# A change to a kernel

A Trainium2 kernel in raw Bass. Each change is traced through the code before it is run; then its result is given, and at the end why.

## The inputs

From the reference program:

~~~python
D_MODEL = 1024
BATCH = 1
SEQ = 512
DEPTH = 2
EPS = 1e-6
N_BRANCHES = 3
POOL_WINDOWS = (2, 4, 8, 16)
POOL_GROUP = 128
POOL_WIDTH = POOL_GROUP * len(POOL_WINDOWS)
SSM_GROUP = 16
SSM_GROUPS = 32
SSM_WIDTH = SSM_GROUP * SSM_GROUPS
SSM_STATE = 64
HEAD_DIM = 64
HEADS_PER_GROUP = 4
ATTN_PATTERNS = ((128, 1), (512, 4), (2048, 16))
ATTN_HEADS = HEADS_PER_GROUP * len(ATTN_PATTERNS)
ATTN_WIDTH = ATTN_HEADS * HEAD_DIM
ATTN_OUT = HEADS_PER_GROUP * HEAD_DIM
ATTN_BLOCK = 128
ROPE_THETA = 10000.0
IN_SPLITS = (POOL_WIDTH, SSM_WIDTH, ATTN_WIDTH, ATTN_WIDTH, ATTN_WIDTH, N_BRANCHES * D_MODEL)
IN_COLS = sum(IN_SPLITS)
PEER_HEADS = 8
PEER_NKEYS = 128
PEER_EXPERTS = PEER_NKEYS * PEER_NKEYS
PEER_QDIM = 256
PEER_TOPK = 16
PEER_CHUNK = 128
kernel_name = "hybrid_pool_s5_dilated_attn_peer"
F32 = jnp.float32
~~~

The reference program's inputs, by name, type and shape:

~~~text
x: float32 [1, 512, 1024]
positions: int32 [1, 512]
norm1_g: float32 [2, 1024]
w_in: float32 [2, 1024, 6400]
pool_w: float32 [2, 4, 128, 128]
pool_scale: float32 [2, 512]
pool_proj: float32 [2, 512, 1024]
ssm_a_re: float32 [2, 32, 64]
ssm_a_im: float32 [2, 32, 64]
ssm_log_dt: float32 [2, 32]
ssm_b_re: float32 [2, 32, 64, 16]
ssm_b_im: float32 [2, 32, 64, 16]
ssm_c_re: float32 [2, 32, 16, 64]
ssm_c_im: float32 [2, 32, 16, 64]
ssm_d: float32 [2, 512]
ssm_glu: float32 [2, 512, 1024]
ssm_proj: float32 [2, 512, 1024]
attn_proj: float32 [2, 256, 1024]
w_out: float32 [2, 1024, 1024]
norm2_g: float32 [2, 1024]
peer_wq: float32 [2, 1024, 2048]
peer_k1: float32 [2, 128, 128]
peer_k2: float32 [2, 128, 128]
peer_u: float32 [2, 16384, 1024]
peer_v: float32 [2, 16384, 1024]
final_g: float32 [1024]
~~~

## The kernel

This version passes the check below. Parts that the changes do not touch are left out, as marked.

~~~python
import math
from collections import deque
from contextlib import ExitStack
import numpy as np
import concourse.bass as bass
from concourse import mybir
F32 = mybir.dt.float32
I32 = mybir.dt.int32
U32 = mybir.dt.uint32
ALU = mybir.AluOpType
ACT = mybir.ActivationFunctionType
AX = mybir.AxisListType
P = 128
L = 512
D = 1024
DEPTH = 2
KD = D // P
NT = L // P
EPS = 1e-6
N = 256
STAGES = 2 * DEPTH
CH = N // 4
POOL_WINDOWS = (2, 4, 8, 16)
PAIRS = 16
HEAD = 64
SLOTS = 4
SCALE = HEAD ** -0.5
NEG = -1e30
LOWEST = -3.0e38
HIST = 16
BLK = 8 * P
RING = 6
PH = 8
TOPK = 16
NKEYS = 128
EXPERTS = NKEYS * NKEYS
PICKS = PH * TOPK
TILES = DEPTH * NT
NU = 6
NV = 6
GROUP = 8
LAG = 12
V_AHEAD = 4
DIAGS = 4
V_G1, V_G2, V_PSCALE, V_D4, V_ARE, V_AIM, V_END = 0, 8, 16, 20, 36, 52, 68
TWO_PI_HI = 6.28125
TWO_PI_MID = 0.0019350051879882812
TWO_PI_LO = 2 * math.pi - TWO_PI_HI - TWO_PI_MID
ROUND = 1.5 * 2.0 ** 23
PI_SAFE = 3.1415925
# ... lines 51 to 53 left out
    def __init__(self, eng, sem):
        self.eng, self.sem, self.n = eng, sem, 0
    def step(self, ins):
        ins.then_inc(self.sem, 1)
        self.n += 1
    def settle(self):
        if self.n:
            self.eng.wait_ge(self.sem, self.n)
    def link(self, ins):
        self.step(ins)
        self.settle()
# ... lines 65 to 81 left out
def attention_order(u, att, fill):
    out = []
    for n, (T, h) in enumerate(att):
        out += [("att_s", u, T, h, g) for g in range(3)] + [("att_e", u, T, h)]
        if n:
            out.append(("att_o", u) + att[n - 1])
        out += fill[n]
        out += [("att_p", u, T, h, part) for part in range(att_parts(T))]
    return out + [("att_o", u) + att[-1]]
def merge_order(u, later=()):
    out = []
    for mm in range(4):
        for b in range(3):
            out += [("branch", u, mm, b), ("gate", u, mm, b)]
    return out + [("out", u, i) for i in range(4)] + list(later) + [("mean", u, 1)]
def query_order(u):
    out = [("htok", u, 0, 0), ("htok", u, 0, 1)]
    for h in range(PH):
        out += [("wq", u, h), ("score", u, h), ("top", 2 * u, h), ("settle", 2 * u, h)]
    for h in range(PH):
        out += [("top", 2 * u + 1, h), ("settle", 2 * u + 1, h)]
    return out + [("htok", u, 1, 0), ("htok", u, 1, 1)]
def stage_order(u):
    out = [("squares", u, 0), ("mean", u, 0), ("ssm_u", u, 0), ("ssm_u", u, 1)]
    out += [("inject", u)] if u % 2 else []
    out += [(kind, u, i) for kind in ("q", "k", "v") for i in range(3)]
    att = [(2 * (u % 2) + T, h) for T in range(2) for h in range(SLOTS)]
    fill = [[("ssm_x", u, 0), ("ssm_x", u, 1)], [("ssm_y", u, 0)], [("ssm_x", u, 2), ("ssm_x", u, 3)], [("ssm_y", u, 1)],
            [("pool_u", u, 0), ("pool_u", u, 1), ("windows", u)], [("glu_gate", u, 0), ("glu_val", u, 0)],
            [("glu_gate", u, 1), ("glu_val", u, 1)], [("mix", u, 0), ("mix", u, 1)]]
    return out + attention_order(u, att, fill) + merge_order(u) + query_order(u)
def att_parts(T):
    return -(-att_blocks(T) // 4)
def att_blocks(T):
    return 2 * (T + 1) + (2 if T else 1)
def att_columns(T):
    w, near = (T + 1) * P, (2 if T else 1) * P
    return ((w, near), (0, w), (w + near, w))
CHAIN = {
# ... lines 121 to 125 left out
    "settle": ("DVE", "ACT"), "angles": ("DVE", "ACT"), "masks": ("PE", "DVE"), "pa": ("DVE", "ACT"), "pb": ("DVE",), "pd": ("DVE",), "ptb": ("DVE",), "pca": ("DVE",),
    "ptab": ("DVE",), "tb": ("PE", "ACT"), "wt": ("PE", "ACT", "DVE"), "drain": ("DVE", "PE", "DVE"), "store": ("DVE",),
}
RINGED = ("mean", "ssm_u", "ssm_x", "ssm_y", "q", "k", "v", "att_s", "att_p", "att_o", "pool_u", "mix", "glu_gate", "glu_val",
          "branch", "gate", "out", "wq", "score", "htok", "tb", "wt")
def weight_of(item, part):
    kind, eng = item[0], CHAIN[item[0]][part]
    if eng == "PE":
        T = item[2] if kind in ("att_s", "att_p", "att_o") else 0
        return {"mean": (8, .45), "ssm_x": (8, .2), "ssm_y": (24, .2), "att_s": (2, .5), "att_p": (4, .25),
                "att_o": (att_blocks(T), .25), "mix": (2, .45), "glu_gate": (8, .45), "glu_val": (8, .45),
                "branch": (8 if item[-1] < 2 else 4, .45) if kind == "branch" else 0, "score": (4, .25), "htok": (4, .2),
                "tb": (4, .2), "wt": (16, .25), "masks": (2, .2), "drain": (8, .2)}.get(kind, (16, .45))
    if eng == "ACT":
        return {"squares": (4, .6), "mean": (1, .5), "ssm_u": (16, .29), "ssm_y": (16, .29), "q": (4, .6), "k": (4, .6),
                "att_e": (1, 1.0), "att_o": (1, .3), "mix": (2, .4), "out": (1, .6), "pa": (2, .3), "wt": (3, .4),
                "settle": (1, .2), "angles": (2, .5)}.get(kind, (1, .65))
    return {"mean": (9, .5), "ssm_x": (22, .42), "inject": (6, .17), "q": (3, .7), "k": (3, .7), "att_s": (1, .6),
            "att_e": (2, .2), "windows": (13, .7), "glu_val": (1, .7), "gate": (2, .7), "out": (1, .7), "top": (30, .35),
            "settle": (3, .2), "angles": (12, .5), "masks": (10, .2), "pa": (45, .2), "pb": (44, .2), "pd": (8, .7), "ptb": (18, .7), "pca": (24, .7), "ptab": (75, .3),
            "wt": (4, .25), "drain": (2, .7)}.get(kind, (1, .3))
def final_part(kind):
    return len(CHAIN[kind]) - 1
def prior(item):
    kind, u = item[0], item[1]
    end = lambda *it: (it, final_part(it[0]))
    if kind == "squares":
        return [end("drain", 2 * u - 4 + i) for i in range(2)] if u >= 2 else []
    if kind == "mean":
        return [end("squares", u, 0)] if item[2] == 0 else [end("out", u, i) for i in range(4)]
    if kind == "ssm_x":
        ready = [end("ssm_u", u, item[2] // 2)] + ([end("inject", u)] if u % 2 else [])
# ... lines 158 to 162 left out
    if kind in ("ssm_u", "q", "k", "v", "pool_u"):
# ... lines 164 to 177 left out
    if kind in ("glu_gate", "glu_val"):
# ... lines 179 to 200 left out
    if kind in ("pd", "ptab"):
        return [end("pb", u)]
    if kind in ("ptb", "pca"):
# ... lines 204 to 209 left out
def freeing_part(item):
    return {"q": 2, "k": 2, "mean": 1, "gate": 2, "out": 1, "wt": 2}.get(item[0], 1)
def whole_order():
    out = first_order()
    for u in range(1, STAGES):
        out += stage_order(u)
    return out
ORDER = whole_order()
RING_UNITS = [item for item in ORDER if item[0] in RINGED]
UNIT = {item: n for n, item in enumerate(RING_UNITS)}
def bank_holder(n):
    item = RING_UNITS[n]
    if item[0] == "branch":
        return ("gate",) + item[1:], 2
    return item, freeing_part(item)
def ordinals(kinds):
    out = {}
    for item in ORDER:
        if item[0] in kinds:
            out[item] = len(out)
    return out
W_IN_MAIN = 3328
PIECE = {}
def layout():
    names = [("ssm_u", m) for m in range(4)] + [("q", m) for m in range(6)] + [("k", m) for m in range(6)]
    names += [("v", i) for i in range(6)] + [("pool_u", g) for g in range(4)] + [("mix",)]
    names += [("glu_gate", i) for i in range(2)] + [("glu_val", i) for i in range(2)]
    for mm in range(4):
        names += [("branch", mm, 0), ("branch", mm, 1), ("branch", mm, 2)]
    names += [("gate", m, b) for m in range(8) for b in range(3)]
    names += [("out", m) for m in range(8)] + [("wq", j) for j in range(16)]
    return {name: n for n, name in enumerate(names)}
LAYOUT = layout()
PIECES = len(LAYOUT)
PARS = ("tab0", "tb0", "tb1", "ca0", "ca1", "wt0", "tab1", "tb2", "tb3", "ca2", "ca3", "wt1")
def pieces_of(item):
    kind, u = item[0], item[1]
    if kind in ("ssm_u", "q", "k", "out", "pool_u"):
# ... lines 248 to 258 left out
    if kind in ("glu_gate", "glu_val"):
# ... lines 260 to 267 left out
def piece_list():
    out, at = [], {}
    for item in RING_UNITS:
        for name in pieces_of(item):
            at[(item[1], name)] = len(out)
            out.append((item[1], name, UNIT[item]))
    return out, at
PIECE_LIST, PIECE_AT = piece_list()
MIX_END = {u: UNIT[("mix", u, 1)] for u in range(STAGES)}
def ring_holders(item):
    out = []
    for name in pieces_of(item):
        c = PIECE_AT[(item[1], name)]
        if c >= RING:
            u, was, _ = PIECE_LIST[c - RING]
            if was[0] == "par" and was[1].startswith("tab"):
                out.append((("ssm_x", u, 2 * int(was[1][3]) + 1), 1))
    return out
SLOT_US = 3.3
FREE_US = 2.0
SOON = 24
def make_plan():
    slots, done = [], {}
    queue = {"ACT": deque(), "DVE": deque(), "TOP": deque(), "PREP": deque()}
    order, at, left = ORDER, 0, None
    u = v = 0
    end_of = {}
    shut = []
    def ready(keys, s):
        return all(k in done and done[k] < s for k in keys)
    def advance(item, part, s):
        done[(item, part)] = s
        chain = CHAIN[item[0]]
        if part + 1 < len(chain):
            enqueue(item, part + 1, s)
    def enqueue(item, part, s):
        eng = CHAIN[item[0]][part]
        if eng == "PE":
            shut.append((item, part, s))
            return
        if eng == "DVE" and item[0] in ("top", "settle"):
            eng = "TOP"
        elif eng == "DVE" and item[0] in ("pa", "pb", "pd", "ptb", "pca", "ptab"):
            eng = "PREP"
        queue[eng].append([item, part, weight_of(item, part)[0], s + 1])
    def read_before(item, s):
        if item[0] != "settle" or item[1] < 2:
            return True
        pick = PICKS * (item[1] - 2) + TOPK * item[2] + TOPK - 1
        return end_of.get(pick, s) + 4 < s
# ... lines 318 to 333 left out
    while at < len(order) or v < TILES * PICKS or any(queue.values()) or shut:
        slot = {"u": None, "v": None, "PE": [], "ACT": [], "DVE": []}
        chosen = (("settle", u // PICKS, u % PICKS // TOPK), 1 if u % GROUP == GROUP - 1 else 0)
        htok = (("htok", u // PICKS // 2, u // PICKS % 2, 1), 1)
        if u < TILES * PICKS and ready([chosen, htok], s):
            slot["u"] = u
        if v < u and v // GROUP * GROUP + GROUP <= u and (v // GROUP * GROUP + GROUP - 1) in end_of \
                and s - end_of[v // GROUP * GROUP + GROUP - 1] >= LAG - GROUP + 1 + v % GROUP:
            slot["v"] = v
        busy = slot["u"] is not None or slot["v"] is not None
        pe = SLOT_US - (1.75 if slot["v"] is not None else 0.05) if busy else FREE_US
        dve = max(0.45, SLOT_US - (1.45 if slot["u"] is not None else 0)) if busy else FREE_US
        act = SLOT_US - 0.6 if busy else FREE_US
        for job in list(shut):
            if job[2] < s:
                slot["PE"].append((job[0], job[1], 0))
                pe -= 1.6
                advance(job[0], job[1], s)
                shut.remove(job)
        while at < len(order) and pe > 0:
            item = order[at]
# ... lines 355 to 389 left out
                enqueue(("drain", tile), 0, s)
# ... lines 391 to 395 left out
PLAN = make_plan()
def gather_order():
    out = []
    for s, slot in enumerate(PLAN):
        if slot["u"] is not None:
            out.append((s, "u", slot["u"]))
        if slot["v"] is not None:
            out.append((s - V_AHEAD, "v", slot["v"]))
    return [(table, pick) for _, table, pick in sorted(out)]
GATHERS = gather_order()
def trunk(nc, x_cm, positions, inv_freq, weights, keys, vecs, log_dt, ssm_bc, pool_edge, table_u, table_v, final_g, out_cm):
    par = nc.dram_tensor("ssm_par", (DEPTH * len(PARS) * P, BLK), F32)
    with ExitStack() as ctx:
        def sb(name, shape, dt=F32):
            return ctx.enter_context(nc.sbuf_tensor(name, shape, dt))
        def sem(name):
            return ctx.enter_context(nc.semaphore(name))
        xT = sb("xT", [P, KD, L])
        cosT = sb("cosT", [P, L])
        sinT = sb("sinT", [P, L])
# ... lines 416 to 434 left out
        TEMP = 9536
        temp = sb("temp", [P, TEMP])
        def tcut(at, n):
            assert at + n <= TEMP, (at, n)
            return temp[:, at:at + n]
# ... lines 440 to 465 left out
        HEAP = 21440
        heap = sb("heap", [P, HEAP])
        used = [0]
        def hcut(n):
            used[0] += n
            assert used[0] <= HEAP, used[0]
            return heap[:, used[0] - n:used[0]]
        rows_u = hcut(NU * D).rearrange("p (j d) -> p j d", d=D)
        rows_v = hcut(NV * D).rearrange("p (j d) -> p j d", d=D)
# ... lines 475 to 477 left out
        tile_sum = hcut(D)
        diag = hcut(DIAGS * P).rearrange("p (j c) -> p j c", c=P)
# ... lines 480 to 498 left out
        w_st = hcut(3 * GROUP).rearrange("p (i k) -> p i k", i=3)
        prep_at = [0]
        def pcut(n):
            prep_at[0] += n
            assert prep_at[0] <= HEAP, prep_at[0]
            return heap[:, prep_at[0] - n:prep_at[0]]
# ... lines 505 to 516 left out
        ps = ctx.enter_context(nc.psum_tensor("ps", [P, 8, 512], F32))
# ... lines 518 to 577 left out
        v_landed = [sem(f"v_landed{j}") for j in range(NV)]
        v_free = [sem(f"v_free{j}") for j in range(NV)]
        dotted = sem("dotted")
        gelued = sem("gelued")
        weighed = sem("weighed")
        diag_ready = sem("diag_ready")
        sum_joined = sem("sum_joined")
        sum_turned = sem("sum_turned")
# ... lines 586 to 588 left out
        ROPED = ordinals(("q", "k"))
        MASKED = ordinals(("att_s",))
        SOFT = ordinals(("att_e",))
        TURNED = ordinals(("att_p",))
        ATT_O = ordinals(("att_o",))
        GATES = ordinals(("gate",))
        SPUN = ordinals(("ssm_x",))
        NORMS = ordinals(("mean",))
        def norm_of(u, which):
            return NORMS[("mean", u, which)] if u < STAGES else 2 * STAGES + which
        def pe_pick(v):
            return True
        def pe_count(v):
            return v
        def pe_pick_at(n):
            return n
        def wait_summed(eng, v):
            eng.wait_ge(v_free[v % NV], v // NV + 1)
        def bank(item):
            return UNIT[item] % 4
        def piece(u, name, at, n):
            return ring[:, PIECE_AT[(u, name)] % RING, at:at + n]
        def run_sp(sp):
            sp.dma_start(xT[:, :, 0:N], x_cm[:, 0, :].rearrange("p (k t) -> p k t", t=N)).then_inc(x_landed[0], 16)
            sp.dma_start(vec[:], vecs).then_inc(small_landed, 16)
# ... lines 614 to 616 left out
            for c, (u, name, n) in enumerate(PIECE_LIST):
                layer = u // 2
                if c >= RING:
                    was_u, was, unit = PIECE_LIST[c - RING]
                    if was[0] == "par" and was[1].startswith("tab"):
                        sp.wait_ge(spun, SPUN[("ssm_x", was_u, 2 * int(was[1][3]) + 1)] + 1)
                    elif was[0] == "mix":
                        sp.wait_ge(tiles_done, MIX_END[was_u] + 1)
                    else:
                        sp.wait_ge(tiles_done, unit + 1)
                if name[0] == "par":
                    k = PARS.index(name[1])
                    sp.wait_ge(par_stored[k], (32 if name[1].startswith("tab") else 16) * (layer + 1))
                    sp.dma_start(ring[:, c % RING, :], par[bass.ts(layer * len(PARS) + k, P), :]).then_inc(w_landed[c % RING], 16)
                else:
                    wide_n = 512 if name[0] == "mix" or (name[0] == "branch" and name[2] == 2) else BLK
# ... lines 633 to 636 left out
                if u % 2 == 1 and u + 1 < STAGES and name == ("wq", 15):
                    sp.wait_ge(tiles_done, UNIT[("score", u, PH - 1)] + 1)
                    sp.dma_start(keysT[:], keys[bass.ts(layer + 1, P), :]).then_inc(keys_landed, 16)
            for half in range(2):
# ... lines 641 to 648 left out
        def run_pool(pool):
# ... lines 650 to 669 left out
            def blocks(layer):
                pool.wait_ge(bc_landed, 16 * (layer + 1))
                for g in range(2):
                    part, cols = slice(64 * g, 64 * g + 64), slice(16 * g, 16 * g + 16)
                    st.step(pool.tensor_copy(b_blk[part, :, :, cols], bc_in[part, 0:2, :, :]))
                    st.step(pool.tensor_copy(c_blk[part, 0, :, cols], bc_in[part, 2, :, :]))
                    st.step(pool.tensor_scalar(c_blk[part, 1, :, cols], bc_in[part, 3, :, :], -1.0, None, ALU.mult))
                st.settle()
                pool.sem_inc(blocks_ready, 1)
# ... lines 679 to 713 left out
            for layer in range(1, DEPTH):
                pool.wait_ge(bbar_ready, layer)
                pool.dma_start(bc_in.rearrange("p s g c -> p (s g c)"), ssm_bc[bass.ts(layer, P), :]).then_inc(bc_landed, 16)
                pool.wait_ge(ca_ready, layer)
                pool.wait_ge(tiles_done, UNIT[("wt", layer - 1, 3)] + 1)
                blocks(layer)
                stores(layer)
# ... lines 721 to 723 left out
            def gather(table, rows, j, pick, landed):
                tile, k = pick // PICKS, pick % PICKS
                pool.indirect_dma_start(rows[:, j, :], None, table,
                                        bass.IndirectOffsetOnAxis(expert[:, tile % 2, k:k + 1], 0)).then_inc(landed, 16)
            for table, pick in GATHERS:
# ... lines 729 to 735 left out
                else:
                    if pick >= NV:
                        pool.wait_ge(v_free[j], pick // NV)
                    gather(table_v, rows_v, j, pick, v_landed[j])
        def run_pe(pe):
            def need(item):
                for name in pieces_of(item):
                    c = PIECE_AT[(item[1], name)]
                    pe.wait_ge(w_landed[c % RING], 16 * (c // RING + 1))
            def unit(item):
                n = UNIT[item]
                if n >= 4:
                    pe.wait_ge(bank_free[n % 4], n // 4)
                need(item)
                return n % 4
            def end(mm):
                mm.then_inc(tiles_done, 1)
            def dense(item, b, names, src, rows_n=8, width=N):
                u = item[1]
                for i, name in enumerate(names):
                    for k in range(rows_n):
                        mm = pe.matmul(ps[:, b, i * width:(i + 1) * width], piece(u, name, k * P, P), src[:, k, :],
                                       start=(k == 0), stop=(k == rows_n - 1))
                        if i == len(names) - 1 and k == rows_n - 1:
                            end(mm)
                        yield
            def emit(item, part):
                kind, u = item[0], item[1]
                if kind == "drain":
                    tile = item[1]
                    pe.wait_ge(sum_joined, 2 * (tile + 1))
                    for c in range(8):
                        mm = pe.transpose(ps[:, 4 + 2 * (tile % 2) + c // 4, (c % 4) * P:(c % 4 + 1) * P],
# ... lines 769 to 792 left out
                elif kind == "out":
                    pe.wait_ge(gate_used, GATES[("gate", u, 3, 2)] + 1)
                    yield from dense(item, b, pieces_of(item), merged)
                elif kind == "wq":
# ... lines 797 to 819 left out
                elif kind == "ssm_y":
                    i = item[2]
                    pe.wait_ge(spun, SPUN[("ssm_x", u, 2 * i + 1)] + 1)
                    for mm_ in range(2):
                        for a in range(4):
# ... lines 825 to 835 left out
                elif kind == "att_s":
                    _, _, T, h, g = item
                    m, part_ = 2 * g + h // 2, slice(HEAD * (h % 2), HEAD * (h % 2) + HEAD)
                    pe.wait_ge(roped, max(ROPED[("q", u, m // 2)], ROPED[("k", u, m // 2)]) + 1)
                    query = qT[part_, m, (T % 2) * P:(T % 2 + 1) * P]
                    first = max(T - 1, 0) * P if g == 0 else 0
# ... lines 842 to 844 left out
                elif kind == "att_p":
                    _, _, T, h, part_ = item
                    pe.wait_ge(weigh_ready, SOFT[("att_e", u, T, h)] + 1)
                    for j in range(4 * part_, min(4 * part_ + 4, att_blocks(T))):
                        mm = pe.matmul(ps[:, b, (j % 4) * P:(j % 4 + 1) * P], srow[:, j * P:(j + 1) * P], weigh_d,
# ... lines 850 to 853 left out
                elif kind == "att_o":
                    _, _, T, h = item
                    pe.wait_ge(p_copied, TURNED[("att_p", u, T, h, att_parts(T) - 1)] + 1)
                    pe.wait_ge(v_ready, 3 * (u + 1))
                    blocks = [(1, t) for t in range(T + 1)] + ([(0, T - 1)] if T else []) + [(0, T)] + [(2, t) for t in range(T + 1)]
# ... lines 859 to 943 left out
                        for s in range(2):
                            mm = pe.matmul(ps[0:32, b, a * P + 32:(a + 1) * P], tb_all[:, pair, s, 3, :],
                                           ca_all[:, pair, s, 0:3, :].rearrange("p j c -> p (j c)"), start=(s == 0), stop=(s == 1))
                            yield
                    end(mm)
                else:
                    raise ValueError(item)
            def sum_pick(v):
                tile, k = v // PICKS, v % PICKS
                pe.wait_ge(diag_ready, pe_count(v) + 1)
                pe.wait_ge(v_landed[v % NV], 16 * (v // NV + 1))
                if k == 0 and tile >= 2:
                    pe.wait_ge(x_home, 2 * (tile - 1))
                for half in range(2):
                    mm = pe.matmul(ps[:, 4 + 2 * (tile % 2) + half, :], diag[:, pe_count(v) % DIAGS, :],
                                   rows_v[:, v % NV, half * 512:(half + 1) * 512], start=(k == 0), stop=(k == PICKS - 1))
                mm.then_inc(v_free[v % NV], 1)
            live = {}
            for slot in PLAN:
                if slot["v"] is not None and pe_pick(slot["v"]):
                    sum_pick(slot["v"])
                for item, part, count in slot["PE"]:
                    work = live.setdefault(item, emit(item, part))
                    if count:
                        for _ in range(count):
                            next(work, None)
                    else:
                        for _ in work:
                            pass
# ... lines 973 to 979 left out
        def run_act(act):
            st = Steps(act, act_steps)
            def done_unit(item):
                act.wait_ge(tiles_done, UNIT[item] + 1)
                return bank(item)
            def squares(u, n):
                t0 = N * (u % 2)
                for i in range(4):
                    act.activation(hT[:, 2 * i:2 * i + 2, :], xT[:, 2 * i:2 * i + 2, t0:t0 + N], ACT.Square).then_inc(squares_done, 1)
                    yield
            def emit(item, part):
                kind, u = item[0], item[1]
                if kind == "squares":
# ... lines 993 to 996 left out
                    if u:
                        act.wait_ge(tiles_done, UNIT[("htok", u - 1, 1, 1)] + 1)
                    yield from squares(u, norm_of(u, 0))
                elif kind == "mean":
# ... lines 1001 to 1007 left out
                elif kind == "ssm_u":
                    b, i = done_unit(item), item[2]
                    if u and i == 0:
                        act.wait_ge(tiles_done, UNIT[("mix", u - 1, 1)] + 1)
                    for a in range(4):
                        for j in range(4):
# ... lines 1014 to 1020 left out
                elif kind == "ssm_y":
                    b, i = done_unit(item), item[2]
                    if u and i == 0:
                        act.wait_ge(gate_used, GATES[("gate", u - 1, 3, 2)] + 1)
                    for j in range(4):
                        for a in range(4):
# ... lines 1027 to 1116 left out
                elif kind == "wq":
                    b, h = done_unit(item), item[2]
                    n = PH * u + h
                    if h >= 2:
                        act.wait_ge(tiles_done, UNIT[("score", u, h - 2)] + 1)
                    act.copy(qh[:, h % 2, :, :].rearrange("p s t -> p (s t)"), ps[:, b, :]).then_inc(q_copied, 1)
                    act.wait_ge(q_copied, n + 1)
# ... lines 1124 to 1140 left out
                elif kind == "htok":
                    _, _, t, half = item
                    b = done_unit(item)
                    if u:
                        act.wait_ge(dotted, PICKS * (2 * u - 1 + t))
                    n = 4 * u + 2 * t + half
                    if n == 0:
# ... lines 1148 to 1152 left out
                elif kind == "settle":
                    h = item[2]
                    act.wait_ge(shifted, PH * u + h + 1)
                    gate = gates[:, u % 2, h * TOPK:(h + 1) * TOPK]
                    act.activation(gate, gate, ACT.Exp, accum_out=gate_s[:, u % 2, h:h + 1]).then_inc(exp_gate, 1)
                    yield
                elif kind == "angles":
# ... lines 1160 to 1188 left out
                        dst = wt_stage[32 * i:32 * i + 32, m // 2, 512 * (m % 2):512 * (m % 2) + 512].rearrange("p (a w) -> p a w", a=4)
                        src = ps[0:32, b, :].rearrange("p (a w) -> p a w", a=4)
                        ins = act.copy(dst[:, :, 32 * i + 32:P], src[:, :, 32:P - 32 * i])
                        if i == 2:
                            ins.then_inc(wt_copied, 1)
                        yield
                else:
                    raise ValueError(item)
            def diag_of(v):
                n, g = pe_count(v), v // GROUP
                act.wait_ge(weighed, g + 1)
                if n >= DIAGS:
                    wait_summed(act, pe_pick_at(n - DIAGS))
                act.activation(diag[:, n % DIAGS, :], ident[:], ACT.Copy,
                               scale=w_st[:, g % 3, v % GROUP:v % GROUP + 1]).then_inc(diag_ready, 1)
            live = {}
            for slot, after in zip(PLAN, PLAN[1:] + [{"v": None}]):
                g = slot["u"]
                if after["v"] is not None and pe_pick(after["v"]):
                    diag_of(after["v"])
                for item, part, count in slot["ACT"]:
                    work = live.setdefault(item, emit(item, part))
                    if count:
                        for _ in range(count):
                            next(work, None)
                    else:
                        for _ in work:
                            pass
# ... lines 1217 to 1222 left out
            for half in range(2):
                act.wait_ge(x_home, 2 * (TILES - 2 + 2 * half))
                if half == 0:
                    act.wait_ge(tiles_done, len(RING_UNITS))
                else:
                    act.wait_ge(out_stored, 16)
                for _ in squares(half, 0):
                    pass
                act.wait_ge(tiles_done, len(RING_UNITS) + half + 1)
                act.activation(rms[:], ps[:, half, 0:N], ACT.Sqrt, bias=eps[:, 0:1]).then_inc(root_done, 1)
        def run_dve(dve):
            st = Steps(dve, dve_steps)
            ts = Steps(dve, top_steps)
            def done_unit(item):
                dve.wait_ge(tiles_done, UNIT[item] + 1)
                return bank(item)
# ... lines 1239 to 1274 left out
            def tt(out, a, b, op):
                st.link(dve.tensor_tensor(out, a, b, op))
            S = lambda i: small[:, i, :]
# ... lines 1278 to 1359 left out
            def square(w_re, w_im, t0, t1):
                st.step(dve.tensor_tensor(t0, w_im, w_im, ALU.mult))
                st.link(dve.tensor_tensor(t1, w_re, w_im, ALU.mult))
                yield
                st.link(dve.tensor_tensor(w_re, w_re, w_re, ALU.mult))
                yield
                st.step(dve.tensor_tensor(w_re, w_re, t0, ALU.subtract))
                st.link(dve.tensor_tensor(w_im, t1, t1, ALU.add))
                yield
            def to_circle(w_re, w_im, t0, t1):
                st.step(dve.tensor_tensor(t0, w_re, w_re, ALU.mult))
                st.link(dve.tensor_tensor(t1, w_im, w_im, ALU.mult))
                yield
                tt(t0, t0, t1, ALU.add)
                yield
                st.link(dve.tensor_scalar(t0, t0, -0.5, 1.5, ALU.mult, ALU.add))
                yield
                st.step(dve.tensor_tensor(w_re, w_re, t0, ALU.mult))
                st.link(dve.tensor_tensor(w_im, w_im, t0, ALU.mult))
                yield
# ... lines 1380 to 1383 left out
                    dve.wait_ge(tiles_done, UNIT[("wt", layer - 1, 3)] + 1)
# ... lines 1385 to 1395 left out
            def prep_powers_in(layer):
                t = [wide[:, i, :].rearrange("p (g c) -> p g c", c=32) for i in range(2)]
                for j in (2, 1, 0):
                    yield from complex_scale(tb_all[:, :, 0, j, :], tb_all[:, :, 1, j, :], tb_all[:, :, 0, j + 1, :],
                                             tb_all[:, :, 1, j + 1, :], S(14), S(15), t[0], t[1])
                dve.sem_inc(tb_ready, 1)
            def prep_powers_out(layer):
                t = [wide[:, i, :].rearrange("p (g c) -> p g c", c=32) for i in range(2)]
                if layer:
                    for k in (3, 4, 9, 10):
                        dve.wait_ge(par_stored[k], 16 * layer)
                for j in range(4):
                    x_re, x_im = (c_blk[:, 0, :, :], c_blk[:, 1, :, :]) if j == 0 else (ca_all[:, :, 0, j - 1, :], ca_all[:, :, 1, j - 1, :])
                    yield from complex_scale(ca_all[:, :, 0, j, :], ca_all[:, :, 1, j, :], x_re, x_im, S(14), S(20), t[0], t[1])
                dve.sem_inc(ca_ready, 1)
# ... lines 1411 to 1427 left out
            def spin(item):
# ... lines 1429 to 1467 left out
                if m >= 2:
                    dve.wait_ge(tiles_done, UNIT[("ssm_y", u, m // 2 - 1)] + 1)
                if u % 2:
                    st.step(dve.tensor_copy(at[:, :, :, 0], carry[:, :, 4 * m:4 * m + 4]))
# ... lines 1472 to 1493 left out
                yield
            def inject(u):
                layer = u // 2
                p_re, p_im = poles[:, layer, 1, :], poles[:, layer, 2, :]
# ... lines 1498 to 1511 left out
            def windows(u):
# ... lines 1513 to 1515 left out
                E = HIST + N
# ... lines 1517 to 1539 left out
                        st.step(dve.tensor_tensor(head, head, edge[:, g, :], ALU.mult))
                        yield
                    st.settle()
                for g, win in enumerate(POOL_WINDOWS):
                    ins = dve.scalar_tensor_tensor(pool_in[:, g, HIST:E], of[g][:, g, HIST:E], 1.0 / win, pool_in[:, g, HIST:E],
                                                   ALU.mult, ALU.subtract)
                    if g == 3:
                        ins.then_inc(pooled, 1)
                    yield
            def angles():
                dve.wait_ge(pos_landed, 96)
                st.link(dve.tensor_copy(angle, posi))
                yield
                st.link(dve.tensor_scalar(angle, angle, freq, None, ALU.mult))
                yield
                yield from reduce_angle(angle, turns, ang_c, wrap)
                dve.sem_inc(angle_ready, 1)
            def masks():
                dve.wait_ge(modmask_done, 1)
                for i, mask in enumerate((mask4, mask16)):
                    for b in range(NT):
                        st.step(dve.tensor_scalar(mask[:, b * P:(b + 1) * P], ps[:, 4 + i, 0:P], -1.0, -NEG, ALU.add, ALU.mult))
                        yield
                st.settle()
                for i, mask in enumerate((mask4, mask16)):
                    st.step(dve.tensor_tensor(mask[:, (NT - 1) * P:], mask[:, (NT - 1) * P:], mask_near[:, P:2 * P], ALU.add))
                    yield
                st.settle()
                dve.sem_inc(masks_ready, 1)
# ... lines 1569 to 1636 left out
            def settle(tile, h):
# ... lines 1638 to 1645 left out
                if tile >= 2:
                    last = PICKS * (tile - 2) + TOPK * (h + 1) - 1
                    dve.wait_ge(v_landed[last % NV], 16 * (last // NV + 1))
                dve.tensor_scalar(expert[:, tile % 2, cols], expert_f[:, cols], float(tile // NT * EXPERTS), None,
                                  ALU.add).then_inc(picks_ready, 1)
                yield
            def scale(u, n, gain, dst):
                t0 = N * (u % 2)
                dve.wait_ge(root_done, n + 1)
                dve.reciprocal(rstd[:], rms[:]).then_inc(normed, 1)
                yield
                dve.wait_ge(normed, 9 * n + 1)
                for k in range(KD):
                    dve.scalar_tensor_tensor(dst[:, k, :], xT[:, k, t0:t0 + N], gain[:, k:k + 1], rstd[:], ALU.mult,
                                             ALU.mult).then_inc(normed, 1)
                    yield
            def emit(item, part):
# ... lines 1663 to 1672 left out
                elif kind in ("q", "k"):
# ... lines 1674 to 1677 left out
                    if kind == "q" and i == 0 and u:
                        dve.wait_ge(tiles_done, UNIT[("score", u - 1, PH - 1)] + 1)
                    two = lambda v: v.rearrange("p (m t) -> p m t", m=2)
                    over = lambda v: v[:, t0:t0 + N].unsqueeze(1).broadcast_to([P, 2, N])
# ... lines 1682 to 1690 left out
                elif kind == "att_s":
# ... lines 1692 to 1696 left out
                    if g == 0:
                        if n:
                            prev = [it for it, i in SOFT.items() if i == n - 1][0]
                            dve.wait_ge(tiles_done, UNIT[("att_p",) + prev[1:] + (att_parts(prev[2]) - 1,)] + 1)
                        st.settle()
                    first, width = att_columns(T)[g]
                    mask = (mask_near[:, 2 * P - width:], mask4[:, NT * P - width:], mask16[:, NT * P - width:])[g]
                    dve.tensor_tensor_reduce(srow[:, first:first + width], ps[:, b, 0:width], mask, 1.0, LOWEST,
                                             ALU.add, ALU.max, stats[:, n % 8, g:g + 1]).then_inc(masked, 1)
                    dve.wait_ge(masked, 4 * n + g + 1)
                    dve.sem_inc(bank_free[b], 1)
# ... lines 1708 to 1733 left out
                elif kind == "gate":
                    _, _, mm, br = item
                    n = GATES[item]
                    by = bank(("branch", u, mm, br))
                    dve.wait_ge(tiles_done, UNIT[("branch", u, mm, br)] + 1)
                    dve.wait_ge(gate_sig, n + 1)
                    to = merged[:, 2 * mm:2 * mm + 2, :].rearrange("p m t -> p (m t)")
                    if br == 0:
                        dve.tensor_tensor(to, ps[:, by, :], sig[:, n % 2, :], ALU.mult).then_inc(gate_used, 1)
                        yield
                        dve.wait_ge(gate_used, n + 1)
                        dve.sem_inc(bank_free[by], 1)
                    else:
# ... lines 1747 to 1751 left out
                        dve.wait_ge(gate_used, n)
                        dve.tensor_tensor(to, to, gated, ALU.add).then_inc(gate_used, 1)
                        yield
                        dve.wait_ge(gate_used, n + 1)
# ... lines 1756 to 1794 left out
                        yield
                    st.settle()
                    dve.sem_inc(wt_ready, 1)
                    dve.sem_inc(bank_free[b], 1)
                elif kind == "drain":
                    tile = item[1]
                    at = 4 + 2 * (tile % 2)
                    if part == 0:
                        wait_summed(dve, PICKS * (tile + 1) - 1)
                        if tile:
                            dve.wait_ge(sum_turned, tile)
                        for half in range(2):
                            dve.tensor_copy(tile_sum[:, half * 512:(half + 1) * 512], ps[:, at + half, :]).then_inc(sum_joined, 1)
                            yield
                    else:
                        dve.wait_ge(sum_turned, tile + 1)
                        t0 = (tile % NT) * P
                        for half in range(2):
                            dst = xT[:, 4 * half:4 * half + 4, t0:t0 + P]
                            dve.tensor_tensor(dst, dst, ps[:, at + half, :].rearrange("p (k c) -> p k c", k=4),
                                              ALU.add).then_inc(x_home, 1)
                            yield
                else:
                    raise ValueError(item)
            def dot(pick):
                tile, g = pick // PICKS, pick // GROUP
                if pick % PICKS == 0:
                    dve.wait_ge(h_copied, 2 * (tile + 1))
                if pick % GROUP == 0 and g >= 3:
                    dve.wait_ge(gelued, g - 2)
                dve.wait_ge(u_landed[pick % NU], 16 * (pick // NU + 1))
                row = rows_u[:, pick % NU, :]
                dve.tensor_tensor_reduce(row, row, h_tok[:, tile % 2, :], 1.0, 0.0, ALU.mult, ALU.add,
                                         act_st[:, g % 3, pick % GROUP:pick % GROUP + 1]).then_inc(dotted, 1)
            def weigh(g):
                tile, k = g * GROUP // PICKS, g * GROUP % PICKS
                h = k // TOPK
                dve.wait_ge(exp_gate, PH * tile + h + 1)
                share = gate_r[:, h:h + 1]
                if k % TOPK == 0:
                    st.link(dve.reciprocal(share, gate_s[:, tile % 2, h:h + 1]))
                dve.wait_ge(gelued, g + 1)
                dve.scalar_tensor_tensor(w_st[:, g % 3, :], gelu_st[:, g % 3, :], share, gates[:, tile % 2, k:k + GROUP], ALU.mult,
                                         ALU.mult).then_inc(weighed, 1)
            live = {}
            pending = deque()
            for n_slot, slot in enumerate(PLAN):
                if slot["u"] is not None:
                    dot(slot["u"])
                    if slot["u"] % GROUP == GROUP - 1:
                        pending.append((slot["u"] // GROUP, n_slot + 2))
                if pending and pending[0][1] <= n_slot:
                    weigh(pending.popleft()[0])
                for item, part, count in slot["DVE"]:
                    work = live.setdefault((item, part), emit(item, part))
                    if count:
                        for _ in range(count):
# ... lines 1852 to 1866 left out
            def _(sp):
                run_sp(sp)
            @block.gpsimd
            def _(pool):
                run_pool(pool)
            @block.tensor
            def _(pe):
                run_pe(pe)
            @block.scalar
            def _(act):
                run_act(act)
            @block.vector
            def _(dve):
                run_dve(dve)
def pack_weights(w_in, pool_w, pool_proj, ssm_glu, ssm_proj, attn_proj, w_out, peer_wq):
    def blocks(w, cols):
        part = w[:, cols]
        return part.reshape(-1, P, part.shape[1]).transpose(1, 0, 2).reshape(P, -1)
# ... lines 1885 to 1911 left out
def kernel(x, positions, norm1_g, w_in, pool_w, pool_scale, pool_proj, ssm_a_re, ssm_a_im, ssm_log_dt,
# ... lines 1913 to 1919 left out
    skips = lambda v: np.tile(v.reshape(DEPTH, PAIRS, 32).transpose(0, 2, 1), (1, 4, 1))
# ... lines 1921 to 1925 left out
    arrays = {
        "x_cm": a["x"][0].reshape(2, N, KD, P).transpose(3, 0, 2, 1).reshape(P, 2, KD * N),
        "positions": a["positions"].astype(np.int32).reshape(1, L),
        "inv_freq": np.tile(np.power(np.float32(10000.0), -np.arange(32, dtype=np.float32) / np.float32(32)), 4)
# ... lines 1930 to 1945 left out
    args = [nc.dram_tensor(k, v.shape, mybir.dt.from_np(v.dtype), kind="ExternalInput").ap() for k, v in arrays.items()]
    args.append(nc.dram_tensor("out_cm", (P, 2, KD * N), F32, kind="ExternalOutput").ap())
# ... lines 1948 to 1952 left out
~~~

## The check

Each version is built for the chip and then run in the instruction-level simulator with its race detector on. The run must end, and the outputs must be finite and agree with the reference within bounds. A version can fail by a data race, a semaphore race, a deadlock, NaN or inf, wrong values, a read of memory that it has not written, or a refusal by the build. The simulator fills memory that was never written with NaN and refuses most reads of bytes that still belong to an earlier tile.

## Change 1, to the kernel above

~~~diff
--- before.py
+++ after.py
@@ -132,18 +132,19 @@
     kind, eng = item[0], CHAIN[item[0]][part]
     if eng == "PE":
         T = item[2] if kind in ("att_s", "att_p", "att_o") else 0
-        return {"mean": (8, .45), "ssm_x": (8, .2), "ssm_y": (24, .2), "att_s": (2, .5), "att_p": (4, .25),
-                "att_o": (att_blocks(T), .25), "mix": (2, .45), "glu_gate": (8, .45), "glu_val": (8, .45),
-                "branch": (8 if item[-1] < 2 else 4, .45) if kind == "branch" else 0, "score": (4, .25), "htok": (4, .2),
-                "tb": (4, .2), "wt": (16, .25), "masks": (2, .2), "drain": (8, .2)}.get(kind, (16, .45))
+        return {"mean": (8, .43), "ssm_x": (8, .28), "ssm_y": (24, .28), "att_s": (1, .25 + .0017 * att_blocks(T) * 43), "att_p": (4, .28),
+                "att_o": (att_blocks(T), .28), "mix": (2, .43), "glu_gate": (8, .43), "glu_val": (8, .43),
+                "branch": (8 if item[-1] < 2 else 4, .43) if kind == "branch" else 0, "score": (4, .28), "htok": (4, .2),
+                "tb": (4, .2), "wt": (16, .28), "masks": (2, .3), "drain": (8, .2)}.get(kind, (16, .43))
     if eng == "ACT":
         return {"squares": (4, .6), "mean": (1, .5), "ssm_u": (16, .29), "ssm_y": (16, .29), "q": (4, .6), "k": (4, .6),
-                "att_e": (1, 1.0), "att_o": (1, .3), "mix": (2, .4), "out": (1, .6), "pa": (2, .3), "wt": (3, .4),
-                "settle": (1, .2), "angles": (2, .5)}.get(kind, (1, .65))
-    return {"mean": (9, .5), "ssm_x": (22, .42), "inject": (6, .17), "q": (3, .7), "k": (3, .7), "att_s": (1, .6),
-            "att_e": (2, .2), "windows": (13, .7), "glu_val": (1, .7), "gate": (2, .7), "out": (1, .7), "top": (30, .35),
-            "settle": (3, .2), "angles": (12, .5), "masks": (10, .2), "pa": (45, .2), "pb": (44, .2), "pd": (8, .7), "ptb": (18, .7), "pca": (24, .7), "ptab": (75, .3),
-            "wt": (4, .25), "drain": (2, .7)}.get(kind, (1, .3))
+                "att_e": (1, .25 + .0011 * att_blocks(item[2]) * P) if kind == "att_e" else 0, "att_o": (1, .3), "mix": (2, .4),
+                "out": (1, .6), "pa": (2, .3), "wt": (3, .4), "settle": (1, .2), "angles": (2, .5), "score": (2, .38)}.get(kind, (1, .65))
+    return {"mean": (9, .62), "ssm_x": (17, .43), "inject": (5, .2), "q": (3, .69), "k": (3, .69), "att_s": (1, .55),
+            "att_e": (2, .24), "windows": (13, .55), "glu_val": (1, .7), "gate": (2 if kind == "gate" and item[3] else 1, .7),
+            "out": (1, .7), "top": (22, .41), "settle": (3, .21), "angles": (12, .5), "masks": (10, .2), "pa": (45, .2),
+            "pb": (44, .2), "pd": (8, .6), "ptb": (18, .55), "pca": (24, .55), "ptab": (75, .3), "wt": (4, .29),
+            "drain": (2, .7)}.get(kind, (1, .3))
 def final_part(kind):
     return len(CHAIN[kind]) - 1
 def prior(item):
@@ -283,7 +284,7 @@
             if was[0] == "par" and was[1].startswith("tab"):
                 out.append((("ssm_x", u, 2 * int(was[1][3]) + 1), 1))
     return out
-SLOT_US = 3.3
+SLOT_US = 3.1
 FREE_US = 2.0
 SOON = 24
 def make_plan():
@@ -340,9 +341,10 @@
         if v < u and v // GROUP * GROUP + GROUP <= u and (v // GROUP * GROUP + GROUP - 1) in end_of \
                 and s - end_of[v // GROUP * GROUP + GROUP - 1] >= LAG - GROUP + 1 + v % GROUP:
             slot["v"] = v
+            slot["v_on"] = "DVE" if v % PICKS % 2 == 1 and v % PICKS < PICKS - 1 and not queue["TOP"] and at < len(order) else "PE"
         busy = slot["u"] is not None or slot["v"] is not None
-        pe = SLOT_US - (1.75 if slot["v"] is not None else 0.05) if busy else FREE_US
-        dve = max(0.45, SLOT_US - (1.45 if slot["u"] is not None else 0)) if busy else FREE_US
+        pe = SLOT_US - (1.75 if slot["v"] is not None and slot["v_on"] == "PE" else 0.05) if busy else FREE_US
+        dve = max(0.45, SLOT_US - (1.45 if slot["u"] is not None else 0) - (1.35 if slot["v"] is not None and slot["v_on"] == "DVE" else 0)) if busy else FREE_US
         act = SLOT_US - 0.6 if busy else FREE_US
         for job in list(shut):
             if job[2] < s:
@@ -403,6 +405,11 @@
             out.append((s - V_AHEAD, "v", slot["v"]))
     return [(table, pick) for _, table, pick in sorted(out)]
 GATHERS = gather_order()
+ON_DVE = [slot["v"] for slot in PLAN if slot["v"] is not None and slot["v_on"] == "DVE"]
+ON_PE = [slot["v"] for slot in PLAN if slot["v"] is not None and slot["v_on"] == "PE"]
+DVE_TURN = {v: n for n, v in enumerate(ON_DVE)}
+PE_TURN = {v: n for n, v in enumerate(ON_PE)}
+DVE_OF_TILE = [[v for v in ON_DVE if v // PICKS == tile] for tile in range(TILES)]
 def trunk(nc, x_cm, positions, inv_freq, weights, keys, vecs, log_dt, ssm_bc, pool_edge, table_u, table_v, final_g, out_cm):
     par = nc.dram_tensor("ssm_par", (DEPTH * len(PARS) * P, BLK), F32)
     with ExitStack() as ctx:
@@ -596,12 +603,6 @@
         NORMS = ordinals(("mean",))
         def norm_of(u, which):
             return NORMS[("mean", u, which)] if u < STAGES else 2 * STAGES + which
-        def pe_pick(v):
-            return True
-        def pe_count(v):
-            return v
-        def pe_pick_at(n):
-            return n
         def wait_summed(eng, v):
             eng.wait_ge(v_free[v % NV], v // NV + 1)
         def bank(item):
@@ -950,17 +951,17 @@
                     raise ValueError(item)
             def sum_pick(v):
                 tile, k = v // PICKS, v % PICKS
-                pe.wait_ge(diag_ready, pe_count(v) + 1)
+                pe.wait_ge(diag_ready, PE_TURN[v] + 1)
                 pe.wait_ge(v_landed[v % NV], 16 * (v // NV + 1))
                 if k == 0 and tile >= 2:
                     pe.wait_ge(x_home, 2 * (tile - 1))
                 for half in range(2):
-                    mm = pe.matmul(ps[:, 4 + 2 * (tile % 2) + half, :], diag[:, pe_count(v) % DIAGS, :],
+                    mm = pe.matmul(ps[:, 4 + 2 * (tile % 2) + half, :], diag[:, PE_TURN[v] % DIAGS, :],
                                    rows_v[:, v % NV, half * 512:(half + 1) * 512], start=(k == 0), stop=(k == PICKS - 1))
                 mm.then_inc(v_free[v % NV], 1)
             live = {}
             for slot in PLAN:
-                if slot["v"] is not None and pe_pick(slot["v"]):
+                if slot["v"] in PE_TURN:
                     sum_pick(slot["v"])
                 for item, part, count in slot["PE"]:
                     work = live.setdefault(item, emit(item, part))
@@ -1195,16 +1196,16 @@
                 else:
                     raise ValueError(item)
             def diag_of(v):
-                n, g = pe_count(v), v // GROUP
+                n, g = PE_TURN[v], v // GROUP
                 act.wait_ge(weighed, g + 1)
                 if n >= DIAGS:
-                    wait_summed(act, pe_pick_at(n - DIAGS))
+                    wait_summed(act, ON_PE[n - DIAGS])
                 act.activation(diag[:, n % DIAGS, :], ident[:], ACT.Copy,
                                scale=w_st[:, g % 3, v % GROUP:v % GROUP + 1]).then_inc(diag_ready, 1)
             live = {}
             for slot, after in zip(PLAN, PLAN[1:] + [{"v": None}]):
                 g = slot["u"]
-                if after["v"] is not None and pe_pick(after["v"]):
+                if after["v"] in PE_TURN:
                     diag_of(after["v"])
                 for item, part, count in slot["ACT"]:
                     work = live.setdefault(item, emit(item, part))
@@ -1546,6 +1547,18 @@
                     if g == 3:
                         ins.then_inc(pooled, 1)
                     yield
+            def sum_pick(v):
+                tile, g, n = v // PICKS, v // GROUP, DVE_TURN[v]
+                dve.wait_ge(weighed, g + 1)
+                dve.wait_ge(v_landed[v % NV], 16 * (v // NV + 1))
+                w = w_st[:, g % 3, v % GROUP:v % GROUP + 1]
+                if v == DVE_OF_TILE[tile][0]:
+                    if tile:
+                        dve.wait_ge(sum_turned, tile)
+                    dve.tensor_scalar(tile_sum, rows_v[:, v % NV, :], w, None, ALU.mult).then_inc(v_free[v % NV], 1)
+                else:
+                    wait_summed(dve, ON_DVE[n - 1])
+                    dve.scalar_tensor_tensor(tile_sum, rows_v[:, v % NV, :], w, tile_sum, ALU.mult, ALU.add).then_inc(v_free[v % NV], 1)
             def angles():
                 dve.wait_ge(pos_landed, 96)
                 st.link(dve.tensor_copy(angle, posi))
@@ -1801,10 +1814,17 @@
                     at = 4 + 2 * (tile % 2)
                     if part == 0:
                         wait_summed(dve, PICKS * (tile + 1) - 1)
-                        if tile:
+                        mine = DVE_OF_TILE[tile]
+                        if mine:
+                            wait_summed(dve, mine[-1])
+                        elif tile:
                             dve.wait_ge(sum_turned, tile)
                         for half in range(2):
-                            dve.tensor_copy(tile_sum[:, half * 512:(half + 1) * 512], ps[:, at + half, :]).then_inc(sum_joined, 1)
+                            to = tile_sum[:, half * 512:(half + 1) * 512]
+                            if mine:
+                                dve.tensor_tensor(to, to, ps[:, at + half, :], ALU.add).then_inc(sum_joined, 1)
+                            else:
+                                dve.tensor_copy(to, ps[:, at + half, :]).then_inc(sum_joined, 1)
                             yield
                     else:
                         dve.wait_ge(sum_turned, tile + 1)
@@ -1839,6 +1859,8 @@
             live = {}
             pending = deque()
             for n_slot, slot in enumerate(PLAN):
+                if slot["v"] in DVE_TURN:
+                    sum_pick(slot["v"])
                 if slot["u"] is not None:
                     dot(slot["u"])
                     if slot["u"] % GROUP == GROUP - 1:
~~~

### Trace

**Step 1. Inventory.**
- `weight_of`: new per-item counts and costs for PE, ACT and DVE. These are planner inputs only.
- `SLOT_US` goes from 3.3 to 3.1.
- `make_plan`: adds `slot["v_on"]` and changes the `pe` and `dve` budgets.
- Module level: `ON_DVE`, `ON_PE`, `DVE_TURN`, `PE_TURN`, `DVE_OF_TILE`.
- `pe_pick`, `pe_count` and `pe_pick_at` are removed. PE `sum_pick` and ACT `diag_of` use `PE_TURN` and `ON_PE`, touching `diag`, `diag_ready`, `v_free`, and PSUM banks 4 to 7.
- DVE gains `sum_pick`: it reads `rows_v` and `w_st`, writes `tile_sum`, waits on `weighed`, `v_landed`, `sum_turned` and `v_free`, and increments `v_free`.
- DVE `drain` part 0 adds PSUM into `tile_sum` when DVE picks exist.
- The DVE loop calls `sum_pick` first in each slot.

**Step 2. Weights.**
Does any new entry index badly? `item[2]` is used only if `kind == "att_e"`, whose items are `("att_e", u, T, h)`, so it is T. `item[3]` is used only for `gate`, where it is b. `att_blocks(T)` with T=0 gives 3 and with T=3 gives 10. The counts feed `next(work, None)`, and a zero count exhausts the generator. Too large a count is harmless. Whether the final piece carries zero lies in the omitted part of `make_plan`. That mechanism is not edited, and earlier counts such as 1 for `att_s` also relied on it.

**Step 3. Names and keys.**
`slot` begins without `v_on`, and `v_on` is assigned together with `v`. The budgets and `ON_DVE` test `v is not None` first. `slot["v"] in PE_TURN` with None is False, and so is the trailing `{"v": None}`. No printed use of the removed helpers remains.

**Step 4. First and last pick of a tile.**
k=0 is even, so it is on PE with `start=True`. k=127 fails `< PICKS - 1`, so it is on PE with `stop=True`. DVE can take only k=1, 3, ..., 125. The accumulation group opens and closes on PE, and `has_written` is cleared by k=0. No PSUM column is left unwritten.

**Step 5. `v_free` with two writers.**
NV=6 is even, so slots 1, 3 and 5 may be incremented by either engine. Could a wait be met by the wrong increment? For v=1 and v=7, the gather of 7 waits `v_free[1] >= 1`, and the consumer of 7 waits `v_landed[1] >= 32`. The increment for 7 therefore follows the increment for 1. The same holds for 61 and 67: the counts are 11 and 12, and the gather of 67 waits for 11. The increments on one semaphore are chained through the gather, whichever engine makes them.

**Step 6. `diag` ring.**
`diag_of` with n=4 waits for `ON_PE[0]`. If the picks alternate, `ON_PE` is 0, 2, 4, 6, 8, so pick 8 waits `v_free[0] >= 1`, made by pick 0's second matmul. PE waits `diag_ready >= PE_TURN[v] + 1`. Both sides use the same numbering, including around 127 and 128. The ring holds.

**Step 7. `w_st` on DVE.**
The read in `sum_pick` follows `wait_ge(weighed, g + 1)`, a completion wait on a same-engine producer. The Trainium skill's VectorE page warns that a `[P,1]` scalar just written on that engine is read stale without one; the wait is present. Is `weigh(g)` earlier in program order? It is issued two slots after the group's last dot, while a v slot needs at least five after `end_of`, if `end_of` is the dot slot; its assignment is omitted. Overwrite by `weigh(g+3)`: sums of group g precede it, and each next `sum_pick` waits for its predecessor's `v_free`. That closes the reuse where another DVE pick comes before `weigh(g+3)`.

**Step 8. `tile_sum` chain.**
A tile's first DVE pick: `tensor_scalar` writes all 1024 columns, so nothing unwritten is read. The next DVE pick waits for that one, then reads and writes `tile_sum`. At drain, DVE waits for the PE pick 127 and for `mine[-1]`, then adds both 512-column halves. PE picks complete in order, so pick 127 covers the earlier ones. The add has one PSUM input and one SBUF input, both fp32. `scalar_tensor_tensor` takes two SBUF tensors starting at partition 0 plus a pointer scalar at partition 0. All are legal and in one quadrant.

**Step 9. Next tile's first DVE pick.**
For tile 1, v=129 may fall two slots after v=127. It executes `dve.wait_ge(sum_turned, tile)`. That needs drain(0) part 0 earlier on DVE, then PE's transposes. Can the DVE pick come before its own engine's drain? The drain is put in with `enqueue(("drain", tile), 0, s)`, ready at s+1. In slot s+1 pick 128 is on PE, so the DVE budget is 3.1 - 1.45 = 1.65 against a drain weight of 1.4. If it is emitted there, PE takes its part in slot s+2 as a `shut` job and the DVE wait is met. If other DVE jobs stand ahead, the wait would precede the drain and hang. The selection from the DVE queue is in omitted lines of `make_plan`, and `v_on` has no printed test of the drain. This is an open risk, not a demonstrated cycle.

**Step 10. `settle` against DVE sums.**
`settle` waits `v_landed[last]`, which needs pick last-6 consumed. That pick is odd and may now be DVE work in a later slot. `read_before` permits `settle` five slots after the dot, while last-6 can be six after. Does it bind? Picks of tile 2u-2 may begin in the middle of stage u-1's queries, after `htok(u-1,0,1)`. By rough budgets a stage's trunk takes about 240 slots, with about 90 in queries, so tile 2u-1 finishes several dozen slots before `settle(2u+1, 7)`. It appears slack, though the exact plan cannot be formed.

**Step 11. Heap overlay.**
`tile_sum` is now written at a tile's first DVE pick rather than after 127. `pcut` shares those bytes. The writer waits on `v_landed`, whose gathers stand after the preparation loop on Pool, and on `weighed`, which depends on ACT's `exp_gate`. The exact `pcut` offsets are omitted. Neighbouring `diag` was already written at v=0.

**Step 12. Weighing.**
No printed race or value error was found. The possible first failure is a deadlock at a tile boundary (step 9), then the one in step 10. Both rest on unseen plan decisions. The riskiest new access is the first `tile_sum` overwrite of a tile, closed for memory by `dve.wait_ge(sum_turned, tile)`. The forecast is a pass, with deadlock as the main alternative.

Verdict before the run: it passes the check (chance of passing: 62 in 100).

### Result

The version deadlocked.

~~~text
DeadlockException: Deadlock detected!
simulate(): machine quiescent with 9 timeline(s) still parked — deadlock:
  Core 0: ACT waits for DVE, DVE waits for PE, PE waits for ACT.
  Core 0: ACT is stuck at I-19405 (Activation, kernel.py:1222): dotted (Sem197) is 141 and must be >= 144. DVE I-32686 (ISA, kernel.py:1847) would add 1, but comes 2 instructions after I-25816, where DVE is stuck; 882 more instructions would add to it.
  Core 0: DVE is stuck at I-25816 (TensorScalarPtr, kernel.py:1558): sum_turned (Sem202) is 0 and must be >= 1. PE I-11856 (Matmult, kernel.py:769) would add 1, but comes 28 instructions after I-11824, where PE is stuck; 7 more instructions would add to it.
  Core 0: PE is stuck at I-11824 (EventSemaphore, just before kernel.py:884): bank_free1 (Sem142) is 48 and must be >= 49. ACT I-19410 (EventSemaphore, just before kernel.py:1058) would add 1, but comes 4 instructions after I-19405, where ACT is stuck; 80 more instructions would add to it.
  Core 0: PL is stuck at I-2164 (RegisterMove, just before kernel.py:727): v_free3 (Sem194) is 21 and must be >= 22. PE I-12679 (Matmult, kernel.py:959) would add 1, but comes 707 instructions after I-11824, where PE is stuck; 149 more instructions would add to it.
  Core 0: SP is stuck at I-371 (DMACopy, kernel.py:634): tiles_done (Sem140) is 197 and must be >= 198. 
~~~

## Trying a fix

Step 9 found this: DVE parks at `sum_turned` 0 of 1, before `drain`'s transposes; PE's `bank_free1` 48 of 49 needs ACT, whose `dotted` 141 of 144 needs DVE's later dots. `v_on` must require the drain's PE part done; `read_before` likewise guards step 10's `settle`.

~~~diff
--- before.py
+++ after.py
@@ -316,5 +316,5 @@
             return True
         pick = PICKS * (item[1] - 2) + TOPK * item[2] + TOPK - 1
-        return end_of.get(pick, s) + 4 < s
+        return end_of.get(pick, s) + 4 < s and pick - NV < v
     def run(eng, budget, s, out):
         while queue[eng] and budget > 0:
@@ -342,5 +342,6 @@
                 and s - end_of[v // GROUP * GROUP + GROUP - 1] >= LAG - GROUP + 1 + v % GROUP:
             slot["v"] = v
-            slot["v_on"] = "DVE" if v % PICKS % 2 == 1 and v % PICKS < PICKS - 1 and not queue["TOP"] and at < len(order) else "PE"
+            turned = v < PICKS or (("drain", v // PICKS - 1), 1) in done
+            slot["v_on"] = "DVE" if turned and v % PICKS % 2 == 1 and v % PICKS < PICKS - 1 and not queue["TOP"] and at < len(order) else "PE"
         busy = slot["u"] is not None or slot["v"] is not None
         pe = SLOT_US - (1.75 if slot["v"] is not None and slot["v_on"] == "PE" else 0.05) if busy else FREE_US
~~~

`advance` records the drain's PE part in `done` before a later slot's choice, so a tile's first DVE pick now stands after its transposes; earlier odd picks go to PE, and the turn lists follow. `settle` can wait only for a landing whose row was already released. The plan shifts slightly, and unseen selection lines or another late wait could still show a hidden fault. A pass is likely. Chance of passing: 80 in 100.

The patched version passed the check.

The pass confirms the deadlock cure; the patched version was not run on a chip. `turned` puts a tile's first DVE pick in a later slot than the previous `drain`'s PE part. The tile's earlier odd picks return to PE, which gives up part of the split; how much depends on the plan, which is not printed. The `read_before` term was not run alone, so neither its need nor its effect is proven; how `v` advances there lies in left-out lines.

## Why change 1 failed

Each engine runs its part of `PLAN` in order, so a wait's producer must be planned where it cannot depend on work behind that wait; `v_on` tested no drain. Before the change, `dve.wait_ge(sum_turned, tile)` stood only in `drain` part 0, at the tile's end. A chip would hang too: these are ordinary semaphore waits, and the Trainium skill's "Debugging Trainium Hangs" names unsatisfiable waits as a cause (not run).

The trace in hindsight. Step 9 reached the right line and then left it as "an open risk, not a demonstrated cycle". Its second branch, that with other DVE jobs ahead "the wait would precede the drain and hang", fits the message better than its first: the transposes were likely planned after pick 129's slot. The message does not show directly whether drain part 0 had run. The printed code showed how thin the margin was: `sum_pick` precedes `dot`, pick 129 may come two slots after 127, and the earliest PE part shares its slot. Step 9 did not follow PE's waits through ACT back to DVE's dots.

Step 12 then forecast a pass over an unclosed cycle. Step 10's suspicion stays undecided: the failing run stopped at the other wait, and the patched version ran with a guard on `settle`. Step 7's "each next `sum_pick` waits for its predecessor's `v_free`" is not true of a tile's first DVE pick, which waits for `sum_turned` instead; that count follows the wait for `mine[-1]` in `drain` part 0.

To carry over. When a change adds a cross-engine wait to a statically planned stream, or moves one earlier, check that neither its producer nor anything ahead of the producer on its engine waits, directly or through other engines, for work queued behind that wait. Here `turned` does this by placing the producer in an earlier slot.
